# A change to a kernel

A Trainium2 kernel in raw Bass. Each change is traced through the code before it is run; then its result is given, and at the end why.

## The inputs

From the reference program:

~~~python
D_MODEL = 1024
BATCH = 1
SEQ = 512
DEPTH = 1
DEC_BATCH = 8
DEC_SEQ = 16
PAST_LEN = 128
CHUNK = 64
Q_BLOCK = 128
N_MIXERS = 2
SB_HEADS = 16
SB_HEAD_DIM = D_MODEL // SB_HEADS
RW_HEAD_DIM = 64
RW_HEADS = D_MODEL // RW_HEAD_DIM
DECAY_LORA = 64
AAA_LORA = 64
GATE_LORA = 160
N_EXPERTS = 16
N_GROUPS = 4
EXPERTS_PER_GROUP = N_EXPERTS // N_GROUPS
TOP_K = 2
D_EXPERT = 512
NORM_EPS = 1e-6
LNX_EPS = 64e-5
kernel_name = 'hybrid_stickbreak_rwkv7_grouped_moe_stream_step'
_drawn_inputs = setup_inputs
def setup_inputs(seed: int = 0) -> dict:
    key = jax.random.key(seed)
    ks = iter(jax.random.split(key, 48))
    f32 = jnp.float32
    nrm = lambda shape, scale: jax.random.normal(next(ks), shape, f32) * scale
    D = D_MODEL
    return {
        'x_prompt': nrm((BATCH, SEQ, D), 1.0),
        'x_sample': nrm((DEC_BATCH, DEC_SEQ, D), 1.0),
        'cache_sb_k': nrm((DEC_BATCH, PAST_LEN, SB_HEADS, SB_HEAD_DIM), 1.0),
        'cache_sb_v': nrm((DEC_BATCH, PAST_LEN, SB_HEADS, SB_HEAD_DIM), 1.0),
        'state_rw_wkv': nrm((DEC_BATCH, RW_HEADS, RW_HEAD_DIM, RW_HEAD_DIM), 0.5),
        'state_rw_shift': nrm((DEC_BATCH, 1, D), 1.0),
        'c_prompt': nrm((BATCH, D), 1.0),
        'c_sample': nrm((DEC_BATCH, D), 1.0),
        'ada_w': nrm((DEPTH, D, 6 * D), 0.5 * D ** -0.5),
        'ada_b': nrm((DEPTH, 6 * D), 0.02),
        'norm_mix_g': 1.0 + nrm((DEPTH, D), 0.02),
        'norm_ffn_g': 1.0 + nrm((DEPTH, D), 0.02),
        'final_norm_g': 1.0 + nrm((D,), 0.02),
        'sb_w_qkv': nrm((D, 3 * D), D ** -0.5),
        'sb_w_o': nrm((D, D), D ** -0.5),
        'rw_mu': jax.random.uniform(next(ks), (6, D), f32, 0.0, 1.0),
        'rw_w_r': nrm((D, D), D ** -0.5),
        'rw_w_k': nrm((D, D), D ** -0.5),
        'rw_w_v': nrm((D, D), D ** -0.5),
        'rw_w0': jax.random.uniform(next(ks), (D,), f32, -5.0, 0.0),
        'rw_w1': nrm((D, DECAY_LORA), D ** -0.5),
        'rw_w2': nrm((DECAY_LORA, D), 0.5 * DECAY_LORA ** -0.5),
        'rw_a0': nrm((D,), 0.3),
        'rw_a1': nrm((D, AAA_LORA), D ** -0.5),
        'rw_a2': nrm((AAA_LORA, D), 0.5 * AAA_LORA ** -0.5),
        'rw_g1': nrm((D, GATE_LORA), D ** -0.5),
        'rw_g2': nrm((GATE_LORA, D), GATE_LORA ** -0.5),
        'rw_k_k': 0.85 + nrm((D,), 0.02),
        'rw_k_a': 1.0 + nrm((D,), 0.02),
        'rw_r_k': nrm((RW_HEADS, RW_HEAD_DIM), 0.1),
        'rw_lnx_g': 1.0 + nrm((D,), 0.02),
        'rw_lnx_b': nrm((D,), 0.02),
        'rw_w_o': nrm((D, D), D ** -0.5),
        'router_w': nrm((D, N_EXPERTS), D ** -0.5),
        'router_bias': nrm((N_EXPERTS,), 0.01),
        'exp_w_gate': nrm((DEPTH, N_EXPERTS, D, D_EXPERT), D ** -0.5),
        'exp_w_up': nrm((DEPTH, N_EXPERTS, D, D_EXPERT), D ** -0.5),
        'exp_w_down': nrm((DEPTH, N_EXPERTS, D_EXPERT, D), D_EXPERT ** -0.5),
    }
def setup_inputs(seed=0):
    import zlib
    import numpy as np
    out = dict(_drawn_inputs(seed))
    spreads = {}
    factors = {'norm_mix_g': 3.01, 'final_norm_g': 2.883}
    for name, (base, spread) in spreads.items():
        noise = np.random.default_rng([zlib.crc32(name.encode()), seed]).standard_normal(out[name].shape)
        drawn = base * np.exp(spread * noise) if base else spread * noise
        out[name] = __import__('jax').numpy.asarray(drawn.astype(out[name].dtype))
    for name, factor in factors.items():
        out[name] = (out[name] * factor).astype(out[name].dtype)
    return out
~~~

## The kernel

This version passes the check below. Parts that the changes do not touch are left out, as marked.

~~~python
from contextlib import ExitStack
import concourse.bass as bass
from concourse import mybir
F32 = mybir.dt.float32
I32 = mybir.dt.int32
BF16 = mybir.dt.bfloat16
F32R = mybir.dt.float32r
ALU = mybir.AluOpType
ACT = mybir.ActivationFunctionType
AX_X = mybir.AxisListType.X
P = 128
D = 1024
KD = D // P
SEQ = 512
NS = 8
SS = 16
NSAM = NS * SS
PAST = 128
TOK = SEQ + NSAM
NT = TOK // P
NTP = SEQ // P
NC = 1 + NS
H = 16
HD = 64
NPAIR = H // 2
CW = 32
NG4 = P // CW
ADW = 512
BIAS_ROW = CW - 1
NE = 16
NGRP = 4
EPG = NE // NGRP
# ... lines 33 to 38 stand in the diff
        build(nc, io, ctx)
def build(nc, io, ctx):
    def sb(name, shape, dt=F32, c=ctx):
        return c.enter_context(nc.sbuf_tensor(name, shape, dt))
    def next_place():
        return -(-nc.sbuf_base // 32) * 32
    def sem(name):
        return ctx.enter_context(nc.semaphore(name))
    x_tok = sb("x_tok", [P, NT, D])
    h_T_at = next_place()
    h_T = sb("h_T", [P, KD, TOK])
    ident = sb("ident", [P, P])
# ... lines 51 to 62 left out
    phase_a = ExitStack()
    o_T_at = next_place()
    o_T = sb("o_T", [P, NPAIR, TOK], c=phase_a)
# ... lines 66 to 68 left out
    ada_w = sb("ada_w", [P, 3, KD, ADW], c=phase_a)
# ... lines 70 to 74 left out
    o_hi = nc.alloc_sbuf_tensor_at("o_hi", [P, NPAIR, TOK], F32R, offset=w_pair_at, align_bytes=32)
    wo_lo = nc.alloc_sbuf_tensor_at("wo_lo", [P, NPAIR, D], F32R, offset=ada_w_at + 4 * KD * ADW, align_bytes=32)
    wo_hi = nc.alloc_sbuf_tensor_at("wo_hi", [P, NPAIR, D // 2], F32R, offset=ada_w_at, align_bytes=32)
# ... lines 78 to 80 left out
    past_v = sb("past_v", [P, NS, P], c=phase_a)
    past_kT_at = next_place()
    past_kT = sb("past_kT", [P, NS, P], c=phase_a)
    q_T = sb("q_T", [P, TOK], c=phase_a)
    k_T = sb("k_T", [P, TOK], c=phase_a)
# ... lines 86 to 122 stand in the diff
    MAX_SLOTS = NE + 2 * TOK // P - 1
    exp_w = sb("exp_w", [P, 2, 3 * 4096])
    gate2 = sb("gate2", [P, 2, D])
# ... lines 126 to 154 left out
    base = sb("base", [P, NE])
# ... lines 156 to 185 left out
    UK = KD // RING
# ... lines 187 to 218 left out
    def zero_rows(n):
        return zeros[:, :].unsqueeze(1).to_broadcast([P, 2 * n, D // 2])
    z = ctx.enter_context(nc.psum_tensor("z", [P, ZC], F32))
    fill_ps = ctx.enter_context(nc.psum_tensor("fill_ps", [P, 2, 512], F32))
# ... lines 223 to 233 stand in the diff
    cv_v = io["cache_sb_v"].rearrange("s k h d -> k s (h d)")
    wo_v = io["sb_w_o"].rearrange("(k p) n -> p k n", p=P)
    xp_v = io["x_prompt"].rearrange("b (t p) d -> p (b t) d", p=P)
# ... lines 237 to 243 left out
    c_loaded = sem("c_loaded")
    x_loaded = sem("x_loaded")
    ada_loaded = [sem(f"ada_loaded{i}") for i in range(4)]
    wqkv_loaded = [sem(f"w{c}_loaded") for c in "qkv"]
    past_k_loaded = sem("past_k_loaded")
    past_v_loaded = sem("past_v_loaded")
    wo_loaded = sem("wo_loaded")
    kv_stored = sem("kv_stored")
    y_stored = sem("y_stored")
    consts_set = sem("consts_set")
    small_dve = sem("small_dve")
    small_act = sem("small_act")
    silu_sig = sem("silu_sig")
# ... lines 257 to 270 left out
    mod_T_mm = sem("mod_T_mm")
    ada_mm = sem("ada_mm")
    ada_kept = sem("ada_kept")
# ... lines 274 to 295 stand in the diff
    exp_loaded = [sem(f"{c}_loaded") for c in ("gate", "up", "down")]
    x_slot_loaded = sem("x_slot_loaded")
# ... lines 298 to 310 left out
    o_hi_ready = sem("o_hi_ready")
    o_lo_ready = sem("o_lo_ready")
    wo_hi_ready = sem("wo_hi_ready")
# ... lines 314 to 407 left out
        first = next_of(0)
# ... lines 409 to 422 left out
        before = next_of(m, -1)
        sp.wait_ge(lo_ready, units_before(m) + 2 * RING + KS)
        sp.nop(nofuse=True)
        sp.wait_ge(exp_loaded[2], 16 * (m + 1))
        sp.nop(nofuse=True)
        load_down(sp, *before, range(0, KS), exp_loaded[2])
        sp.wait_ge(down_ready, m)
        sp.nop(nofuse=True)
        load_down(sp, *before, range(KS, KF), last_down_loaded)
        sp.wait_ge(x_slot_loaded, 16 * m)
        sp.nop(nofuse=True)
# ... lines 434 to 445 left out
        more = {} if cond is None else {"cond": cond}
        dst = exp_w[:, bass.ds(b, 1), i * 4096:(i + 1) * 4096].rearrange("p b (k f) -> p b k f", f=(FE, FE, D)[i])
        src = io[("exp_w_gate", "exp_w_up", "exp_w_down")[i]][0].rearrange("e (p k) f -> p e k f", p=P)
        sp.dma_start(dst, src[:, bass.ds(e, 1)], **more).then_inc(exp_loaded[i], 16)
    def load_down(sp, e, cond, ks, done):
        dst = exp_w[:, bass.ds(e % 2, 1), 8192 + ks[0] * D:8192 + ks[0] * D + len(ks) * D].rearrange("p b (k f) -> p b k f", f=D)
        src = io["exp_w_down"][0].rearrange("e (p k) f -> p e k f", p=P)
# ... lines 453 to 466 left out
    def phase_b_pool(pool):
# ... lines 468 to 476 left out
        pool.affine_select(out=before_b[:, :], in_=before_b[:, :], compare_op=ALU.is_gt, fill=0.0, base=0,
                           pattern=[[1, P]], channel_multiplier=-1).then_inc(consts_b, 1)
# ... lines 479 to 501 left out
        for i, first in enumerate((-2.0 * P, -1.0 * P, -2.0 * P - 1.0)):
# ... lines 503 to 527 left out
        pool.nop(nofuse=True)
        pool.wait_ge(y_slot_stored, 16 * (m + 1))
        pool.nop(nofuse=True)
# ... lines 531 to 537 left out
        pool.nop(nofuse=True)
        pool.wait_ge(y_slot_stored, 16 * (m + 2))
        pool.nop(nofuse=True)
        gather_early(TILES[2:])
        for t in TILES:
            pool.indirect_dma_start(out=late_y[:, t, :], out_offset=None, in_=slots_out[:, :],
                                    in_offset=bass.IndirectOffsetOnAxis(ap=fetch_i[:, t, 1:2], axis=0)
                                    ).then_inc(gathered[t], 16)
    def rms(act, src, dst, done, count):
        act.activation(sq_tmp[:, :], src, ACT.Square, accum_out=dst).then_inc(sq_ready, 1)
# ... lines 548 to 553 stand in the diff
        for k in range(NPAIR):
            if k < NPAIR - 1:
# ... lines 556 to 558 left out
            act.activation(wo_hi[:, k, :], w_o[:, k, D // 2:D], ACT.Copy).then_inc(wo_hi_ready, 1)
        last = NT - 1
# ... lines 561 to 707 left out
    def rest_of_wo(dve, c, k):
        cols = slice(c * D // 2, (c + 1) * D // 2)
        dve.wait_ge(wo_hi_ready, c * NPAIR + k + 1)
        dve.tensor_tensor(wo_lo[:, k, cols], w_o[:, k, cols], wo_hi[:, k, :].bitcast(F32),
                          ALU.subtract).then_inc(wo_lo_ready, 1)
# ... lines 713 to 725 left out
        cols = slice(c * D // 2, (c + 1) * D // 2)
# ... lines 727 to 974 left out
    def project_out(pe, q, ks=range(NPAIR)):
        def acc(lhsT, rhs, start=False, stop=False):
            return pe.matmul(proj_ps(q), lhsT, rhs, start=start, stop=stop, skip_group_check=True)
        c, t = divmod(q, NT)
        if 2 <= q < 4:
            pe.wait_ge(rows_kept_act, 2)
        elif 4 <= q < 6:
            pe.wait_ge(rows_kept, 4)
        elif q >= 6:
            pe.wait_ge(proj_kept, q - 3)
        toks = slice(t * P, (t + 1) * P)
        for k in ks:
            if t == 0:
                pe.wait_ge(wo_lo_ready, c * NPAIR + k + 1)
                if c == 0:
                    pe.wait_ge(o_lo_ready, k + 1)
            acc(o_hi[:, k, toks], wo_hi[:, k, :], start=(k == 0))
            acc(o_hi[:, k, toks], wo_lo[:, k, 512 * c:512 * c + 512])
            mm = acc(o_lo[:, k, toks], wo_hi[:, k, :], stop=(k == NPAIR - 1))
            if q == NT - 1 and k < NPAIR - 1:
                mm.then_inc(wo_used, 1)
        if NPAIR - 1 in ks:
            mm.then_inc(proj_ready, 1)
# ... lines 998 to 1004 left out
    def phase_b_pe(pe):
        def acc(out, lhsT, rhs, start=False, stop=False):
            return pe.matmul(out, lhsT, rhs, start=start, stop=stop, skip_group_check=True)
        def spread(r):
            kind, part = r // 2, r % 2
            for c in range(2):
# ... lines 1011 to 1015 left out
                else:
                    mm = acc(out, sel_tok_r[:, part, :].bitcast(F32), mod_rows[:, j, :], start=True, stop=True)
            mm.then_inc(rows_mm, 1)
        pe.wait_ge(ada_kept, 4 + NPAIR)
        pe.wait_ge(bias_loaded, 16)
# ... lines 1021 to 1027 stand in the diff
        spread(3)
        project_out(pe, 0, range(NPAIR - 2, NPAIR))
        project_out(pe, 1, range(NPAIR - 2, NPAIR))
# ... lines 1031 to 1034 left out
        def turn_h2(u, ks=range(KD)):
# ... lines 1036 to 1219 left out
    FILLS = 9
# ... lines 1221 to 1225 left out
    def _(sp):
# ... lines 1227 to 1243 left out
        def store_pair(p):
            sp.wait_ge(fill_kept, (p + 1) * FILLS)
            c = bass.ds(p * P, P)
            sp.dma_start(kp_v[:, :, c], k_tok[:, 0:NTP, :]).then_inc(kv_stored, 16)
            sp.dma_start(vp_v[:, :, c], v_tok[:, 0:NTP, :]).then_inc(kv_stored, 16)
            sp.dma_start(ks_v[:, c], k_tok[:, NTP, :]).then_inc(kv_stored, 16)
            sp.dma_start(vs_v[:, c], v_tok[:, NTP, :]).then_inc(kv_stored, 16)
        load_pair(0, True)
        sp.dma_start(past_v[:, :, :], cv_v[:, :, 0:P]).then_inc(past_v_loaded, 16)
        sp.wait_ge(ada_mm, 1)
# ... lines 1254 to 1276 stand in the diff
    def _(pool):
# ... lines 1278 to 1293 stand in the diff
                               base=-CW * g, pattern=[[-1, NC]], channel_multiplier=1).then_inc(consts_set, 1)
            pool.affine_select(out=sel_tok[:, 0, :], in_=sel_tok[:, 0, :], compare_op=ALU.not_equal, fill=1.0,
                               base=-CW * g, pattern=[[0, P]], channel_multiplier=1).then_inc(consts_set, 1)
            pool.affine_select(out=sel_tok[:, 1, :], in_=sel_tok[:, 1, :], compare_op=ALU.not_equal, fill=1.0,
                               base=-CW * g - 1, pattern=[[-1, NS], [0, SS]],
                               channel_multiplier=1).then_inc(consts_set, 1)
# ... lines 1300 to 1326 stand in the diff
        act.wait_ge(c_loaded, 80)
        act.activation(c_tmp[0:NC, :], c_rows[0:NC, :], ACT.Sigmoid).then_inc(silu_sig, 1)
# ... lines 1329 to 1341 left out
        act.wait_ge(ada_mm, 3)
        split_w(0, [0])
        for k in range(KD):
            act.wait_ge(hT_ready, k + 1)
            act.activation(h_hi[:, k, 0:SEQ], h_T[:, k, 0:SEQ], ACT.Copy).then_inc(h_hi_ready, 1)
        split_w(0, [1, 2])
# ... lines 1348 to 1383 stand in the diff
            act.wait_ge(o_ready, p + 1)
            act.activation(o_T[:, bass.ds(p, 1), 0:SEQ], zb(0).unsqueeze(1), ACT.Copy)
            act.activation(o_T[:, bass.ds(p, 1), SEQ:TOK], zb(1, 0, P).unsqueeze(1), ACT.Copy).then_inc(o_kept, 1)
            if split:
                split_w(p + 2)
            if last:
                for k in (NPAIR - 2, NPAIR - 1):
                    act.wait_ge(o_kept, k + 2)
                    act.activation(o_hi[:, k, :], o_T[:, k, :], ACT.Copy).then_inc(o_hi_ready, 1)
# ... lines 1393 to 1398 left out
    def _(dve):
        dve.wait_ge(silu_sig, 1)
        dve.tensor_tensor(c_rows[0:NC, :], c_rows[0:NC, :], c_tmp[0:NC, :], ALU.mult).then_inc(silu_ready, 1)
        dve.wait_ge(setup_T, 1)
        dve.wait_ge(consts_set, 8)
        dve.tensor_copy(c_T[:, :, 0:NC], fill_ps[:, 0, 0:KD * NC].rearrange("p (k c) -> p k c", c=NC)).then_inc(setup_T_used, 1)
# ... lines 1405 to 1412 stand in the diff
            dve.wait_ge(ada_mm, j + 1)
            dve.tensor_copy(mod_rows[:, j, :], fill_ps[:, 1, :]).then_inc(ada_kept, 1)
        dve.wait_ge(mod_T_mm, 1)
        dve.tensor_tensor(mod_T[:, :, :], fill_ps[:, 0, 0:2 * KD * NC].rearrange("p (k c) -> p k c", c=NC),
                          ada_bT[:, 0:2 * KD].unsqueeze(2).to_broadcast([P, 2 * KD, NC]), ALU.add).then_inc(small_dve, 1)
# ... lines 1418 to 1438 left out
        def keep(p, f):
            dve.wait_ge(fill_ready, p * FILLS + fill_place(f) + 1)
            src = zb(4) if f == 8 else fill_ps[:, f % 2, :]
            blocks = src.rearrange("p (s k) -> p s k", k=P)
            if f == 0:
                ins = dve.tensor_scalar(q_T[:, 0:SEQ], src, SCALE, None, ALU.mult)
            elif f == 1:
                ins = dve.tensor_copy(k_T[:, 0:SEQ], src)
            elif f == 2:
                ins = dve.tensor_copy(v_T[:, :], src)
            elif f == 3:
                ins = dve.tensor_copy(qkv_s[:, :, :], blocks[:, 0:3])
            elif f < 6:
                ins = dve.tensor_copy(past_kT[:, 4 * (f - 4):4 * (f - 4) + 4, :], blocks)
            elif f == 6:
                dve.tensor_copy(k_tok[:, NTP, :], qkv_s[:, 1, :])
                ins = dve.tensor_copy(k_tok[:, 0:NTP, :], blocks)
            elif f == 7:
                dve.tensor_copy(v_tok[:, NTP, :], qkv_s[:, 2, :])
# ... lines 1458 to 1463 stand in the diff
        for a in range(2):
            ks = slice(4 * a, 4 * a + 4)
            hs = h_T[:, ks, SEQ:TOK]
            dve.wait_ge(xsT_ready, KD + 1 + a)
            for k in range(4 * a, 4 * a + 4):
                hv = h_T[:, k, SEQ:TOK].rearrange("p (s q) -> p s q", q=SS)
                src = zb(2 + a, 128 * (k % 4), 128 * (k % 4) + 128).rearrange("p (s q) -> p s q", q=SS)
# ... lines 1471 to 1478 left out
        dve.tensor_tensor(h_lo[:, :, SEQ:TOK], h_T[:, :, SEQ:TOK], h_hi[:, :, SEQ:TOK].bitcast(F32),
                          ALU.subtract).then_inc(h_lo_ready, 1)
        def keep_slice(p, src):
            dve.wait_ge(ada_mm, p + 5)
            dve.tensor_copy(mod_rows[:, bass.ds(p, 1), :], src.unsqueeze(1)).then_inc(ada_kept, 1)
# ... lines 1484 to 1552 stand in the diff
                split_w(p + 2)
        for f in (1, 2, 3, 4, 5, *LATE_FILLS):
            keep(0, f)
        dve.tensor_copy(zero_f[:, :], eps1[:, :]).then_inc(o_kept, 1)
        split_w(1)
        dve.wait_ge(consts_set, 11 + 3 * NG4)
# ... lines 1559 to 1565 stand in the diff
    def _(pe):
        def ada_slice(src, out):
            for k in range(KD):
                g = k % NG4
                mm = pe.matmul(out[CW * g:CW * g + CW, :], c_T[:, k, :], src[:, k, :],
                               start=(k < NG4), stop=(k >= NG4), skip_group_check=True)
            return mm
# ... lines 1573 to 1604 left out
        def project(p, f, first=False):
            out = fill_ps[:, f % 2, :]
            if f == 0 and not first:
                pe.wait_ge(fill_kept, p * FILLS - 1)
            elif f == 1 and not first:
                pe.wait_ge(fill_kept, p * FILLS)
# ... lines 1611 to 1617 stand in the diff
            if f < 3:
                pe.wait_ge(wp_lo_ready, 3 * p + f + 1)
                for k in range(KD):
                    if first and f == 0:
# ... lines 1622 to 1637 left out
            elif f < 8:
                src = (k_T, v_T)[f - 6]
# ... lines 1640 to 1642 left out
            mm.then_inc(fill_ready, 1)
        def acc(out, lhsT, rhs, start=False, stop=False):
# ... lines 1645 to 1738 stand in the diff
            transposes([xs[NTP][:, k * P:(k + 1) * P] for k in range(4 * a, 4 * a + 4)],
                       zb(2 + a)).then_inc(xsT_ready, 1)
        for f in (1, 2, 3, 4, 5, *LATE_FILLS):
# ... lines 1742 to 1748 stand in the diff
        "norm_mix_g", "norm_ffn_g", "final_norm_g", "sb_w_qkv", "sb_w_o", "router_w", "router_bias",
        "exp_w_gate", "exp_w_up", "exp_w_down"]
_OUTS = {"y_prompt": (1, SEQ, D), "y_sample": (NS, SS, D), "k_prompt": (1, SEQ, H, HD), "v_prompt": (1, SEQ, H, HD),
         "k_sample": (NS, SS, H, HD), "v_sample": (NS, SS, H, HD)}
def kernel(**inputs):
# ... lines 1754 to 1758 left out
    for name in _INS:
        a = _np.ascontiguousarray(inputs[name])
        arrays[f"in_{name}"] = a
        io[name] = nc.dram_tensor(f"in_{name}", a.shape, mybir.dt.from_np(a.dtype), kind="ExternalInput").ap()
    for name, shape in _OUTS.items():
        io[name] = nc.dram_tensor(f"out_{name}", shape, F32, kind="ExternalOutput").ap()
# ... lines 1765 to 1768 left out
~~~

## The check

Each version is built for the chip and then run in the instruction-level simulator with its race detector on. The run must end, and the outputs must be finite and agree with the reference within bounds. A version can fail by a data race, a semaphore race, a deadlock, NaN or inf, wrong values, a read of memory that it has not written, or a refusal by the build. The simulator fills memory that was never written with NaN and refuses most reads of bytes that still belong to an earlier tile.

## Change 1, to the kernel above

~~~diff
--- before.py
+++ after.py
@@ -33,6 +33,7 @@
 FE = 512
 KF = FE // P
 EPS = 1e-6
+HIDDEN = -1e30
 SCALE = HD ** -0.5
 def stream_step(nc, io):
     with ExitStack() as ctx:
@@ -86,37 +87,27 @@
     v_T_at = next_place()
     v_T = sb("v_T", [P, SEQ], c=phase_a)
     qkv_s = sb("qkv_s", [P, 3, P], c=phase_a)
-    sb("sums_end", [P, P], c=phase_a)
     k_tok = sb("k_tok", [P, NT, P], c=phase_a)
     v_tok = sb("v_tok", [P, NT, P], c=phase_a)
-    ntri_at = next_place()
-    ntri = sb("ntri", [P, P], c=phase_a)
-    ntri_r = nc.alloc_sbuf_tensor_at("ntri_r", [P, P], F32R, offset=ntri_at, align_bytes=32)
-    nones_at = next_place()
-    nones = sb("nones", [P, P], c=phase_a)
-    nones_r = nc.alloc_sbuf_tensor_at("nones_r", [P, P], F32R, offset=nones_at, align_bytes=32)
+    hidden = sb("hidden", [P, 4, P], BF16, c=phase_a)
+    ident_b = sb("ident_b", [P, P], BF16, c=phase_a)
+    q_eo = sb("q_eo", [P, 2, P], c=phase_a)
     zeros = sb("zeros", [P, D // 2], c=phase_a)
     c_T = sb("c_T", [P, KD, CW], c=phase_a)
     ZC = 6 * 512
     ZH = ZC // 2
-    SELF = 2048 + 256
-    PAST_AT = SELF + P
     ew_at = next_place()
     ew_t = sb("ew_t", [P, ZC], c=phase_a)
-    ew_sp = sb("ew_sp", [P, ZC], c=phase_a)
+    ew_a = sb("ew_a", [P, ZC], c=phase_a)
     ew_w = sb("ew_w", [P, ZC], c=phase_a)
-    sp_hi = nc.alloc_sbuf_tensor_at("sp_hi", [P, ZC], F32R, offset=ew_at, align_bytes=32)
-    sp_lo = nc.alloc_sbuf_tensor_at("sp_lo", [P, ZC], F32R, offset=ew_at + 8 * ZC, align_bytes=32)
     rows_lo = nc.alloc_sbuf_tensor_at("rows_lo", [P, 6, ADW], F32R, offset=mod_rows_at, align_bytes=32)
     rows_hi = nc.alloc_sbuf_tensor_at("rows_hi", [P, 6, ADW], F32R, offset=ew_at, align_bytes=32)
-    sp_sums = nc.alloc_sbuf_tensor_at("sp_sums", [P, 2, 4 * P], F32, offset=v_T_at, align_bytes=32)
-    sums_lo = nc.alloc_sbuf_tensor_at("sums_lo", [P, 2, 4 * P], F32R, offset=v_T_at, align_bytes=32)
-    sums_hi = nc.alloc_sbuf_tensor_at("sums_hi", [P, 2, 4 * P], F32R, offset=past_kT_at, align_bytes=32)
+    ada_w11 = nc.alloc_sbuf_tensor_at("ada_w11", [P, KD, ADW], F32, offset=h_T_at, align_bytes=32)
     ada_w3 = nc.alloc_sbuf_tensor_at("ada_w3", [P, KD, ADW], F32, offset=ew_at + 4 * (ZC + 2 * D), align_bytes=32)
     c_rows = mod_rows[:, 6:8, :].rearrange("p a n -> p (a n)")
     c_tmp = mod_rows[:, 4:6, :].rearrange("p a n -> p (a n)")
     in_rows = v_T[0:64, 0:P]
-    xs = [ew_t[:, 0:1024], ew_t[:, 1024:2048], ew_t[:, 2048:3072], ew_sp[:, 0:1024], ew_sp[:, 1024:2048]]
+    xs = [ew_t[:, 0:1024], ew_t[:, 1024:2048], ew_t[:, 2048:3072], ew_a[:, 0:1024], ew_a[:, 1024:2048]]
     x_sq = o_T[:, :, :].rearrange("p k n -> p (k n)")[:, 0:D]
     w_o = ada_w[:, 1:3, :, :].rearrange("p a k n -> p (a k n)").rearrange("p (k n) -> p k n", n=D)
     phase_a.close()
@@ -223,11 +214,15 @@
     turned_pick = z[:, 2048:2048 + NT * P]
     def zb(b, a=0, e=512):
         return z[:, 512 * b + a:512 * b + e]
-    def blocks_of(buf, first, step, n):
-        lo = first - first % step
-        return buf[:, lo:lo + step * n].rearrange("p (n c) -> p n c", c=step)[:, :, first % step:first % step + P]
-    def two_of(buf, first, step):
-        return bass.AP(tensor=buf, offset=first, ap=[[ZC, P], [step, 2], [1, P]])
+    def backwards(buf, first, n):
+        return bass.AP(tensor=buf, offset=first + n - 1, ap=[[ZC, P], [-1, n]])
+    Q_ROWS = (896, 0, 512, 1024)
+    PAST_ROWS = 256
+    SEGMENTS = ((1024, 512), (512, 384), (896, P), (0, 256), (256, 256))
+    K_ROWS = (0, 512, 1024, 896)
+    SELF_T, PAST_T = 1280, 1408
+    TURNS = tuple((K_ROWS[kb] + P * (qt - kb), Q_ROWS[qt] + P * kb) for kb in range(NTP) for qt in range(kb, NTP)) \
+        + ((SELF_T, PAST_ROWS + P), (PAST_T, PAST_ROWS))
     ada_v = io["ada_w"].rearrange("o (k p) n -> p (o k) n", p=P)
     qkv_v = io["sb_w_qkv"].rearrange("(k p) n -> p k n", p=P)
     ck_v = io["cache_sb_k"].rearrange("s k h d -> k s (h d)")
@@ -274,22 +269,15 @@
     z_ready = sem("z_ready")
     fill_ready = sem("fill_ready")
     fill_kept = sem("fill_kept")
-    abs_ready = sem("abs_ready")
-    exp_ready = sem("exp_ready")
-    ln_ready = sem("ln_ready")
-    sp_ready = sem("sp_ready")
-    sp_masked = sem("sp_masked")
-    keep_sum = sem("keep_sum")
-    sp_hi_ready = sem("sp_hi_ready")
-    sp_lo_ready = sem("sp_lo_ready")
-    sums_ready = sem("sums_ready")
-    sums_hi_ready = sem("sums_hi_ready")
-    sums_lo_ready = sem("sums_lo_ready")
-    tri_ready = sem("tri_ready")
+    hidden_set = sem("hidden_set")
+    left_ready = sem("left_ready")
+    take_ready = sem("take_ready")
+    scanned = sem("scanned")
+    ident_b_ready = sem("ident_b_ready")
     sel_ready = sem("sel_ready")
-    logw_ready = sem("logw_ready")
     w_ready = sem("w_ready")
-    w_masked = sem("w_masked")
+    wT_mm = sem("wT_mm")
+    wT_kept = sem("wT_kept")
     o_ready = sem("o_ready")
     o_kept = sem("o_kept")
     rows_loaded = sem("rows_loaded")
@@ -548,6 +536,7 @@
         act.wait_ge(sq_ready, count)
         act.activation(dst, dst, ACT.Sqrt, scale=1.0 / D, bias=eps1[:, 0:1]).then_inc(done, 1)
     def phase_b_act(act):
+        act.wait_ge(wo_loaded, 32)
         for r, dst in ((1, gate1), (3, shift2)):
             act.wait_ge(rows_mm, r + 1)
             act.activation(dst[:, 1, :], pair_ps(r), ACT.Copy).then_inc(rows_kept_act, 1)
@@ -1021,7 +1010,8 @@
         pe.wait_ge(sel_ready, 1)
         spread(0)
         spread(1)
-        project_out(pe, 1, range(3, NPAIR - 2))
+        project_out(pe, 0, range(4, NPAIR - 2))
+        project_out(pe, 1, range(NPAIR - 2))
         pe.wait_ge(o_kept, 1 + NPAIR)
         spread(2)
         pe.wait_ge(rows_kept, 1)
@@ -1254,23 +1244,25 @@
         sp.dma_start(ada_w[:, 0], ada_v[:, :, 4 * ADW:5 * ADW]).then_inc(ada_loaded[0], 16)
         sp.dma_start(slots_out_z[:, 0:2, :], zero_rows(1)).then_inc(y_slot_stored, 16)
         load_pair(1, False)
-        def serve_pair(p, more, w_o_too=False):
+        def serve_pair(p, more, last_loads=False):
             sp.dma_start(slots_in_z[:, bass.ds(p * 2 * ZIN, 2 * ZIN), :], zero_rows(ZIN)).then_inc(zeros_stored, 16)
             sp.dma_start(slots_out_z[:, bass.ds(p * 2 * ZOUT + 2, 2 * ZOUT), :], zero_rows(ZOUT)).then_inc(zeros_stored, 16)
             store_pair(p)
             if more:
                 load_pair(p + 2, False)
+            if last_loads:
+                sp.wait_ge(fill_ready, (NPAIR - 1) * FILLS + 4)
+                sp.dma_start(w_o[:, :, 0:D // 2], wo_v[:, :, 0:D // 2]).then_inc(wo_loaded, 16)
+                sp.dma_start(ada_w11[:, :, :], ada_v[:, :, 11 * ADW:12 * ADW]).then_inc(ada_loaded[0], 16)
+                sp.dma_start(w_o[:, :, D // 2:D], wo_v[:, :, D // 2:D]).then_inc(wo_loaded, 16)
             sp.wait_ge(o_ready, p + 1)
             sp.dma_start(past_v[:, :, :], cv_v[:, :, bass.ds((p + 1) * P, P)]).then_inc(past_v_loaded, 16)
-            if w_o_too:
-                sp.wait_ge(fill_ready, NPAIR * FILLS)
-                sp.dma_start(w_o[:, 0:NPAIR // 2], wo_v[:, 0:NPAIR // 2]).then_inc(wo_loaded, 16)
-            sp.wait_ge(ada_mm, p + 5)
-            sp.dma_start(ada_w[:, 0], ada_v[:, :, bass.ds((p + 5) * ADW, ADW)]).then_inc(ada_loaded[0], 16)
+            if not last_loads:
+                sp.wait_ge(ada_mm, p + 5)
+                sp.dma_start(ada_w[:, 0], ada_v[:, :, bass.ds((p + 5) * ADW, ADW)]).then_inc(ada_loaded[0], 16)
         with sp.Fori(0, NPAIR - 2) as p:
             serve_pair(p, True)
-        serve_pair(NPAIR - 2, False, w_o_too=True)
-        sp.dma_start(w_o[:, NPAIR // 2:NPAIR], wo_v[:, NPAIR // 2:NPAIR]).then_inc(wo_loaded, 16)
+        serve_pair(NPAIR - 2, False, last_loads=True)
         store_pair(NPAIR - 1)
         phase_b_sync(sp)
     @block.gpsimd
@@ -1278,16 +1270,16 @@
         pool.memset(ident[:, :], 0.0).then_inc(consts_set, 1)
         pool.memset(sum_sel[:, :], 0.0).then_inc(consts_set, 1)
         pool.memset(sel_tok[:, :, :], 0.0).then_inc(consts_set, 1)
-        pool.memset(ntri[:, :], -1.0).then_inc(consts_set, 1)
-        pool.memset(nones[:, :], -1.0).then_inc(consts_set, 1)
+        pool.memset(hidden[:, :, :], 0.0).then_inc(consts_set, 1)
+        pool.memset(q_eo[:, :, :], 0.0).then_inc(consts_set, 1)
         pool.memset(eps1[:, :], EPS).then_inc(consts_set, 1)
         pool.memset(zeros[:, :], 0.0).then_inc(consts_set, 1)
         pool.memset(c_T[:, :, :], 0.0).then_inc(consts_set, 1)
         pool.wait_ge(consts_set, 8)
         pool.affine_select(out=ident[:, :], in_=ident[:, :], compare_op=ALU.not_equal, fill=1.0, base=0,
                            pattern=[[-1, P]], channel_multiplier=1).then_inc(consts_set, 1)
-        pool.affine_select(out=ntri[:, :], in_=ntri[:, :], compare_op=ALU.is_ge, fill=0.0, base=0,
-                           pattern=[[-1, P]], channel_multiplier=1).then_inc(consts_set, 1)
+        pool.affine_select(out=hidden[:, 0:2, :], in_=hidden[:, 0:2, :], compare_op=ALU.is_gt, fill=HIDDEN, base=0,
+                           pattern=[[0, 2], [-1, P]], channel_multiplier=1).then_inc(consts_set, 1)
         for g in range(NG4):
             pool.wait_ge(consts_set, 10 + 3 * g)
             pool.affine_select(out=sum_sel[:, :], in_=sum_sel[:, :], compare_op=ALU.not_equal, fill=1.0,
@@ -1300,27 +1292,14 @@
         pool.wait_ge(consts_set, 10 + 3 * NG4)
         pool.affine_select(out=sel_tok[:, :, :], in_=sel_tok[:, :, :], compare_op=ALU.not_equal, fill=1.0,
                            base=-BIAS_ROW, pattern=[[0, 2], [0, P]], channel_multiplier=1).then_inc(consts_set, 1)
-        def causal(buf, half):
-            for first, step, n in (((0, 512, 3), (1408, 512, 1)), ((1536, 384, 2), (2048, 256, 4)))[half]:
-                v = buf[:, first:first + P] if n == 1 else blocks_of(buf, first, step, n)
-                last = pool.affine_select(out=v, in_=v, compare_op=ALU.is_gt, fill=0.0, base=0,
-                                          pattern=[[0, n], [1, P]] if n > 1 else [[1, P]], channel_multiplier=-1)
-            return last
-        def mask(buf, ready, done, p):
-            pool.wait_ge(ready, 2 * p + 1)
-            pool.nop(nofuse=True)
-            causal(buf, 0).then_inc(done, 1)
-            pool.wait_ge(ready, 2 * p + 2)
-            pool.nop(nofuse=True)
-            causal(buf, 1).then_inc(done, 1)
-            pool.wait_ge(done, 3 * p + 2)
-            pool.nop(nofuse=True)
-            v = blocks_of(buf, SELF, 512, 2).rearrange("p a (s q) -> p a s q", s=NS)
-            pool.affine_select(out=v, in_=v, compare_op=ALU.is_ge, fill=0.0, base=0,
-                               pattern=[[0, 2], [-SS, NS], [0, SS]], channel_multiplier=1).then_inc(done, 1)
-        with pool.Fori(0, NPAIR) as p:
-            mask(ew_sp, sp_ready, sp_masked, p)
-            mask(ew_w, w_ready, w_masked, p)
+        pool.affine_select(out=hidden[:, 3, :], in_=hidden[:, 3, :], compare_op=ALU.is_gt, fill=HIDDEN, base=0,
+                           pattern=[[-1, P]], channel_multiplier=1).then_inc(hidden_set, 1)
+        pool.wait_ge(hidden_set, 1)
+        own = hidden[:, 3, :].rearrange("p (s j) -> p s j", s=NS)
+        pool.affine_select(out=own, in_=own, compare_op=ALU.is_ge, fill=HIDDEN, base=SS - 1,
+                           pattern=[[SS, NS], [0, SS]], channel_multiplier=-1).then_inc(hidden_set, 1)
+        for k in range(NPAIR):
+            rest_of_wo(pool, 0, k)
         phase_b_pool(pool)
     @block.scalar
     def _(act):
@@ -1348,36 +1327,35 @@
         act.wait_ge(hT_ready, KD + 2 * KD)
         act.activation(h_hi[:, :, SEQ:TOK], h_T[:, :, SEQ:TOK], ACT.Copy).then_inc(h_hi_ready, 1)
         split_w(1)
+        act.preload_act_table(ACT.Sigmoid)
         def attend(p, split, last=False):
-            halves = (slice(0, ZH), slice(ZH, ZC))
+            heads = (slice(0, ZH), slice(ZH, ZC))
+            def round_o(ks):
+                for k in ks:
+                    act.activation(o_hi[:, k, :], o_T[:, k, :], ACT.Copy).then_inc(o_hi_ready, 1)
+            def round_wo(ks):
+                for k in ks:
+                    act.activation(wo_hi[:, k, :], w_o[:, k, 0:D // 2], ACT.Copy).then_inc(wo_hi_ready, 1)
             if last:
                 act.wait_ge(fill_ready, NPAIR * FILLS)
                 act.wait_ge(o_kept, NPAIR - 1)
-                for k in range(NPAIR - 2):
-                    act.activation(o_hi[:, k, :], o_T[:, k, :], ACT.Copy).then_inc(o_hi_ready, 1)
-            for i, a in enumerate(halves):
-                act.wait_ge(abs_ready, 2 * p + i + 1)
-                act.activation(ew_t[:, a], ew_t[:, a], ACT.Exp, scale=-1.0).then_inc(exp_ready, 1)
-            for i, a in enumerate(halves):
-                act.wait_ge(exp_ready, 2 * p + i + 1)
-                act.activation(ew_t[:, a], ew_t[:, a], ACT.Ln, bias=1.0).then_inc(ln_ready, 1)
-            for i, a in enumerate(halves):
-                act.wait_ge(sp_masked, 3 * p + (1, 3)[i])
-                act.activation(sp_hi[:, a], ew_sp[:, a], ACT.Copy).then_inc(sp_hi_ready, 1)
-            act.activation(sums_hi[:, :, 0:P], blocks_of(ew_sp, 2048, 512, 2), ACT.Copy).then_inc(sums_hi_ready, 1)
-            act.wait_ge(sums_ready, 3 * p + 3)
-            act.activation(sums_hi[:, :, P:4 * P], sp_sums[:, :, P:4 * P], ACT.Copy).then_inc(sums_hi_ready, 1)
+                round_o(range(2))
+                act.wait_ge(wo_loaded, 16)
+                act.wait_ge(ada_mm, 3 + NPAIR)
+                round_wo(range(2))
+            act.wait_ge(z_ready, p + 1)
+            for a in heads:
+                act.activation(ew_a[:, a], z[:, a], ACT.Sigmoid, scale=-1.0).then_inc(left_ready, 1)
+            for a in heads:
+                act.activation(ew_t[:, a], z[:, a], ACT.Sigmoid).then_inc(take_ready, 1)
             if last:
-                act.wait_ge(wo_loaded, 32)
-                act.wait_ge(ada_mm, 4 + NPAIR)
-                for k in range(NPAIR - 2):
-                    act.activation(wo_hi[:, k, :], w_o[:, k, 0:D // 2], ACT.Copy).then_inc(wo_hi_ready, 1)
-            act.wait_ge(logw_ready, p + 1)
-            for a in halves:
-                act.activation(ew_w[:, a], z[:, a], ACT.Exp).then_inc(w_ready, 1)
+                round_o(range(2, NPAIR - 2))
+                round_wo(range(2, NPAIR - 2))
+            for h, a in enumerate(heads):
+                act.wait_ge(wT_mm, 2 * p + h + 1)
+                act.activation(ew_w[:, a], z[:, a], ACT.Copy).then_inc(wT_kept, 1)
             if last:
-                for k in (NPAIR - 2, NPAIR - 1):
-                    act.activation(wo_hi[:, k, :], w_o[:, k, 0:D // 2], ACT.Copy).then_inc(wo_hi_ready, 1)
+                round_wo((NPAIR - 2, NPAIR - 1))
                 act.wait_ge(bias_loaded, 16)
                 for j in range(6):
                     act.activation(rows_hi[:, j, :], mod_rows[:, j, :], ACT.Copy).then_inc(rows_hi_ready, 1)
@@ -1405,8 +1383,7 @@
         dve.tensor_copy(ada_bT[:, :], fill_ps[:, 0, 128:128 + 6 * KD]).then_inc(setup_T_used, 1)
         dve.tensor_copy(norm_gT[:, :], fill_ps[:, 0, 128 + 6 * KD:128 + 8 * KD]).then_inc(setup_T_used, 1)
         dve.wait_ge(consts_set, 10)
-        dve.tensor_copy(ntri_r[:, :], ntri[:, :]).then_inc(tri_ready, 1)
-        dve.tensor_copy(nones_r[:, :], nones[:, :]).then_inc(tri_ready, 1)
+        dve.tensor_copy(ident_b[:, :], ident[:, :]).then_inc(ident_b_ready, 1)
         dve.wait_ge(std_ready, 1)
         dve.reciprocal(rstd[:, :], rstd[:, :]).then_inc(rstd_ready, 1)
         for j in range(4):
@@ -1458,6 +1435,10 @@
                 ins = dve.tensor_copy(v_tok[:, 0:NTP, :], blocks)
             elif f == 8:
                 dve.tensor_scalar(q_T[:, SEQ:TOK], src[:, 0:P], SCALE, None, ALU.mult)
+                for e in range(2):
+                    cols = src[:, 0:P].rearrange("p (g e i) -> p g e i", e=2, i=SS)[:, :, e, :]
+                    dst = q_eo[:, e, :].rearrange("p (g e i) -> p g e i", e=2, i=SS)[:, :, e, :]
+                    dve.tensor_scalar(dst, cols, SCALE, None, ALU.mult)
                 ins = dve.tensor_copy(k_T[:, SEQ:TOK], src[:, P:2 * P])
             ins.then_inc(fill_kept, 1)
         keep(0, 0)
@@ -1484,69 +1465,46 @@
         def rest_of_o(k):
             dve.wait_ge(o_hi_ready, k + 1)
             dve.tensor_tensor(o_lo[:, k, :], o_T[:, k, :], o_hi[:, k, :].bitcast(F32), ALU.subtract).then_inc(o_lo_ready, 1)
-        last_q = sp_sums[:, :, P:2 * P]
-        two_q = sp_sums[:, :, 2 * P:4 * P]
-        def attend(p, more, split, slice_too=True):
-            halves = (slice(0, ZH), slice(ZH, ZC))
+        def attend(p, more, split):
+            def scan(h):
+                dve.wait_ge(left_ready, 2 * p + h + 1)
+                for first, n in SEGMENTS:
+                    first += h * ZH
+                    ins = dve.tensor_tensor_scan(backwards(ew_a, first, n), backwards(ew_a, first, n), zeros[:, 0:n], 1.0,
+                                                 ALU.mult, ALU.add)
+                ins.then_inc(scanned, 1)
+            def weigh(h):
+                a, b = h * ZH, h * ZH + ZH - 1
+                dve.wait_ge(take_ready, 2 * p + h + 1)
+                dve.wait_ge(scanned, 2 * p + h + 1)
+                dve.tensor_tensor(ew_t[:, a:b], ew_t[:, a:b], ew_a[:, a + 1:b + 1], ALU.mult).then_inc(w_ready, 1)
             if not more:
-                for k in range(3):
+                for k in range(2):
                     rest_of_o(k)
-            for i, a in enumerate(halves):
-                dve.wait_ge(z_ready, 2 * p + i + 1)
-                dve.tensor_scalar(ew_t[:, a].bitcast(I32), z[:, a].bitcast(I32), 0x7FFFFFFF, None,
-                                  ALU.bitwise_and).then_inc(abs_ready, 1)
+            scan(0)
+            scan(1)
             if more:
                 keep(p + 1, 0)
-            else:
-                keep_slice(p - 1, fill_ps[:, 1, :])
-                for k in range(3, NPAIR - 2):
-                    rest_of_o(k)
-            for i, a in enumerate(halves):
-                dve.wait_ge(ln_ready, 2 * p + i + 1)
-                dve.scalar_tensor_tensor(out=ew_sp[:, a], in0=z[:, a], scalar=0.0, in1=ew_t[:, a],
-                                         op0=ALU.max, op1=ALU.add).then_inc(sp_ready, 1)
+            weigh(0)
             if more:
                 keep(p + 1, 1)
-            dve.wait_ge(sp_hi_ready, 2 * p + 1)
-            dve.tensor_tensor(sp_lo[:, halves[0]], ew_sp[:, halves[0]], sp_hi[:, halves[0]].bitcast(F32),
-                              ALU.subtract).then_inc(sp_lo_ready, 1)
-            dve.wait_ge(sp_masked, 3 * p + 3)
-            dve.tensor_tensor(last_q, blocks_of(ew_sp, 2048 + P, 512, 2), blocks_of(ew_sp, 1408, 512, 2),
-                              ALU.add).then_inc(sums_ready, 1)
-            dve.tensor_tensor(two_q[:, :, 0:P], blocks_of(ew_sp, 1024 + P, 512, 2), blocks_of(ew_sp, 2048, 512, 2),
-                              ALU.add).then_inc(sums_ready, 1)
-            dve.wait_ge(sums_ready, 3 * p + 1)
-            dve.tensor_tensor(two_q[:, :, P:2 * P], blocks_of(ew_sp, 1024 + 2 * P, 512, 2), last_q,
-                              ALU.add).then_inc(sums_ready, 1)
-            dve.wait_ge(sp_hi_ready, 2 * p + 2)
-            dve.tensor_tensor(sp_lo[:, halves[1]], ew_sp[:, halves[1]], sp_hi[:, halves[1]].bitcast(F32),
-                              ALU.subtract).then_inc(sp_lo_ready, 1)
-            dve.wait_ge(sums_hi_ready, 2 * p + 1)
-            dve.tensor_tensor(sums_lo[:, :, 0:P], blocks_of(ew_sp, 2048, 512, 2), sums_hi[:, :, 0:P].bitcast(F32),
-                              ALU.subtract).then_inc(sums_lo_ready, 1)
-            dve.wait_ge(sums_hi_ready, 2 * p + 2)
-            dve.tensor_tensor(sums_lo[:, :, P:4 * P], sp_sums[:, :, P:4 * P], sums_hi[:, :, P:4 * P].bitcast(F32),
-                              ALU.subtract).then_inc(sums_lo_ready, 1)
+            weigh(1)
             if more:
-                dve.wait_ge(logw_ready, p + 1)
                 for f in (2, 3, 4, 5, 8):
                     keep(p + 1, f)
-            if not more:
+                dve.wait_ge(kv_stored, 64 * (p + 1))
+                dve.wait_ge(o_ready, p + 1)
+                for f in (6, 7):
+                    keep(p + 1, f)
+                keep_slice(p, zb(3))
+            else:
                 keep_slice(p, fill_ps[:, 1, :])
-                for k in range(NPAIR):
-                    rest_of_wo(dve, 0, k)
+                for k in range(2, NPAIR - 2):
+                    rest_of_o(k)
                 for j in range(6):
                     dve.wait_ge(rows_hi_ready, j + 1)
                     dve.tensor_tensor(rows_lo[:, j, :], mod_rows[:, j, :], rows_hi[:, j, :].bitcast(F32),
                                       ALU.subtract).then_inc(rows_lo_ready, 1)
-            if more:
-                dve.wait_ge(kv_stored, 64 * (p + 1))
-                dve.wait_ge(o_ready, p + 1)
-                for f in (6, 7):
-                    keep(p + 1, f)
-                if slice_too:
-                    keep_slice(p, zb(5))
-            else:
                 for k in (NPAIR - 2, NPAIR - 1):
                     rest_of_o(k)
             if split:
@@ -1559,7 +1517,7 @@
         dve.tensor_copy(sel_tok_r[:, :, :], sel_tok[:, :, :]).then_inc(sel_ready, 1)
         with dve.Fori(0, NPAIR - 2) as p:
             attend(p, True, True)
-        attend(NPAIR - 2, True, False, slice_too=False)
+        attend(NPAIR - 2, True, False)
         attend(NPAIR - 1, False, False)
         phase_b_dve(dve)
     @block.tensor
@@ -1611,7 +1569,7 @@
             elif f == 8:
                 out = zb(4)
                 if not first:
-                    pe.wait_ge(w_ready, 2 * p)
+                    pe.wait_ge(wT_kept, 2 * p)
                 pe.wait_ge(fill_kept, p * FILLS + 4)
             elif f >= 2:
                 pe.wait_ge(fill_kept, p * FILLS + f - 1)
@@ -1645,94 +1603,85 @@
             return pe.matmul(out, lhsT, rhs, start=start, stop=stop, skip_group_check=True)
         def acc(out, lhsT, rhs, start=False, stop=False):
             return pe.matmul(out, lhsT, rhs, start=start, stop=stop, skip_group_check=True)
-        def scores(p, slices):
+        def scores(p):
             pe.wait_ge(fill_kept, p * FILLS + 7)
             pe.wait_ge(o_kept, p + 1)
-            def score(h, bank, a, k, queries, start):
+            def score(h, at, queries, keys, start=False):
                 d = slice(HD * h, HD * h + HD)
-                n = queries.stop - queries.start
-                return acc(zb(bank + h, a, a + n), k[d], q_T[d, queries], start=start)
+                at += h * ZH
+                return acc(z[:, at:at + keys.stop - keys.start], q_T[d, queries], k_T[d, keys], start=start)
             for h in range(2):
-                score(h, 0, 0, k_T[:, 0:P], slice(0, SEQ), True)
+                score(h, Q_ROWS[3], slice(3 * P, SEQ), slice(0, SEQ), True)
             for h in range(2):
-                score(h, 2, 0, k_T[:, P:2 * P], slice(P, SEQ), True)
+                score(h, Q_ROWS[2], slice(2 * P, 3 * P), slice(0, 3 * P), True)
             for h in range(2):
-                mm = score(h, 2, 384, k_T[:, 3 * P:4 * P], slice(3 * P, SEQ), False)
+                score(h, Q_ROWS[0], slice(0, P), slice(0, P))
+            pe.wait_ge(ada_kept, p + 4)
+            for h in range(2):
+                score(h, Q_ROWS[1], slice(P, 2 * P), slice(0, 2 * P), True)
+            for h in range(2):
+                score(h, PAST_ROWS + P, slice(SEQ, TOK), slice(SEQ, TOK))
+            for e in range(2):
+                for g in range(NG4):
+                    for h in range(2):
+                        d, at, own = slice(HD * h, HD * h + HD), h * ZH + PAST_ROWS, slice(CW * g, CW * g + CW)
+                        acc(z[own, at:at + P], q_eo[d, e, own], past_kT[d, 2 * g + e, :])
+            pe.wait_ge(ident_b_ready, 1)
+            pe.wait_ge(hidden_set, 2)
+            for h in range(2):
+                for at, lo, hi in ((Q_ROWS[3] + 3 * P, 0, 1), (Q_ROWS[2] + 2 * P, 0, 2), (Q_ROWS[1] + P, 1, 4)):
+                    at += h * ZH
+                    mm = acc(z[:, at:at + P * (hi - lo)], ident_b[:, :],
+                             hidden[:, lo:hi, :].rearrange("p a n -> p (a n)"), stop=True)
             mm.then_inc(z_ready, 1)
-            pe.wait_ge(ada_kept, slices)
-            for h in range(2):
-                score(h, 4, 0, k_T[:, 2 * P:3 * P], slice(2 * P, SEQ), True)
-            for h in range(2):
-                score(h, 4, 256, k_T[:, SEQ:TOK], slice(SEQ, TOK), False)
-            for s in range(NS):
-                for h in range(2):
-                    mm = score(h, 4, 384 + SS * s, past_kT[:, s, :], slice(SEQ + SS * s, SEQ + SS * (s + 1)), False)
-            mm.then_inc(z_ready, 1)
-        def keep_sums(p):
-            pe.wait_ge(tri_ready, 2)
-            for b in range(6):
-                if b % 3 == 0:
-                    pe.wait_ge(sp_lo_ready, 2 * p + 1 + b // 3)
-                acc(zb(b), ntri_r[:, :], sp_hi[:, 512 * b:512 * b + 512])
-                acc(zb(b), ntri_r[:, :], sp_lo[:, 512 * b:512 * b + 512])
-            for sp in (sp_hi, sp_lo):
-                for h in range(2):
-                    acc(two_of(z, 2048 + 512 * h + P, PAST_AT - 2048 - P), nones_r[:, :],
-                        two_of(sp, 1408 + 512 * h, SELF - 1408))
-            for h in range(2):
-                acc(zb(h, P, 2 * P), nones_r[:, :].bitcast(F32), ew_sp[:, 1024 + 512 * h:1024 + 512 * h + P])
-            pe.wait_ge(sums_lo_ready, 2 * p + 2)
-            for h in range(2):
-                for sums in (sums_hi, sums_lo):
-                    acc(zb(h, 2 * P, 4 * P), nones_r[:, :], sums[:, h, 2 * P:4 * P])
-                    mm = acc(zb(2 + h, P, 3 * P), nones_r[:, :], sums[:, h, 0:2 * P], stop=(h == 1))
-            mm.then_inc(logw_ready, 1)
+        def turn_w(p, h):
+            pe.wait_ge(w_ready, 2 * p + h + 1)
+            for dst, src in TURNS:
+                mm = pe.transpose(z[:, h * ZH + dst:h * ZH + dst + P], ew_t[:, h * ZH + src:h * ZH + src + P], ident[:, :])
+            mm.then_inc(wT_mm, 1)
         def values(p):
-            pe.wait_ge(w_masked, 3 * p + 3)
+            pe.wait_ge(wT_kept, 2 * p + 2)
             pe.wait_ge(fill_kept, (p + 1) * FILLS)
             pe.wait_ge(past_v_loaded, 16 * (p + 1))
             for kb in range(NTP):
                 for h in range(2):
-                    src = (512 * h, 1024 + 512 * h, 2048 + 512 * h, 1408 + 512 * h)[kb]
+                    src = h * ZH + K_ROWS[kb]
                     n = SEQ - kb * P
                     acc(z[HD * h:HD * h + HD, kb * P:SEQ], v_tok[:, kb, HD * h:HD * h + HD],
                         ew_w[:, src:src + n], start=(kb == 0))
             for h in range(2):
                 acc(z[HD * h:HD * h + HD, 512:640], v_tok[:, NTP, HD * h:HD * h + HD],
-                    ew_w[:, SELF + 512 * h:SELF + 512 * h + P], start=True)
+                    ew_w[:, h * ZH + SELF_T:h * ZH + SELF_T + P], start=True)
             for s in range(NS):
                 for h in range(2):
-                    c = PAST_AT + 512 * h + SS * s
+                    c = h * ZH + PAST_T + SS * s
                     mm = acc(z[HD * h:HD * h + HD, 512 + SS * s:512 + SS * (s + 1)],
                              past_v[:, s, HD * h:HD * h + HD], ew_w[:, c:c + SS])
             mm.then_inc(o_ready, 1)
-        def modulate(p, out):
+        def modulate(p, src, out):
             pe.wait_ge(ada_loaded[0], 16 * (p + 2))
-            ada_slice(ada_w[:, 0], out).then_inc(ada_mm, 1)
-        def attend(p, more, slice_too=True):
-            scores(p, p + 4 if more else p + 3)
+            ada_slice(src, out).then_inc(ada_mm, 1)
+        def attend(p, more):
+            scores(p)
             if more:
                 for f in range(3):
                     project(p + 1, f)
-            else:
-                pe.wait_ge(fill_kept, NPAIR * FILLS)
-                modulate(p - 1, fill_ps[:, 1, :])
-                pe.wait_ge(ada_kept, p + 4)
-                modulate(p, fill_ps[:, 1, :])
-            keep_sums(p)
-            if more:
+                turn_w(p, 0)
+                turn_w(p, 1)
                 for f in (3, 4, 5, 8):
                     project(p + 1, f)
-            else:
-                project_out(pe, 0, range(NPAIR - 2))
-                pe.wait_ge(ada_kept, 4 + NPAIR)
-                project_out(pe, 1, range(3))
-            values(p)
-            if more:
+                values(p)
                 for f in (6, 7):
                     project(p + 1, f)
-            if more and slice_too:
-                modulate(p, zb(5))
+                modulate(p, ada_w[:, 0], zb(3))
+                return
+            pe.wait_ge(fill_kept, NPAIR * FILLS)
+            project_out(pe, 0, range(2))
+            modulate(p, ada_w11, fill_ps[:, 1, :])
+            turn_w(p, 0)
+            turn_w(p, 1)
+            project_out(pe, 0, range(2, 4))
+            values(p)
         project(0, 0, first=True)
         for a in range(2):
             pe.wait_ge(hT_ready, 3 + a)
@@ -1742,7 +1691,7 @@
             project(0, f, first=True)
         with pe.Fori(0, NPAIR - 2) as p:
             attend(p, True)
-        attend(NPAIR - 2, True, slice_too=False)
+        attend(NPAIR - 2, True)
         attend(NPAIR - 1, False)
         phase_b_pe(pe)
 _INS = ["x_prompt", "x_sample", "cache_sb_k", "cache_sb_v", "c_prompt", "c_sample", "ada_w", "ada_b",
~~~

### Trace

1. Hunks in order.
 - `HIDDEN` added. `ntri`, `nones`, `sp_*` and `sums_*` removed. `hidden`, `ident_b`, `q_eo` and `ada_w11` (at `h_T_at`) added. `ew_sp` becomes `ew_a`.
 - `backwards`, `Q_ROWS`, `SEGMENTS`, `K_ROWS` and `TURNS` added; semaphores replaced.
 - `phase_b_act` first waits `wo_loaded` 32. `phase_b_pe` takes more of `project_out`.
 - SP: `w_o` is loaded by column halves with slice 11 between them, after `fill_ready` 67.
 - Pool: masks are built once, then `rest_of_wo(pool, 0, k)`.
 - ACT: Sigmoid of both signs, then copies of the turned weights.
 - DVE: `scan`, `weigh`, `q_eo` in `keep` 8.
 - PE: new `scores` (queries on partitions), `turn_w`, `values` addresses, and `modulate` into `zb(3)`.

2. Do the scores cover z, and do the start flags keep partial sums? Per head there are 1536 columns. q3 takes 1024..1535, q2 512..895, q0 896..1023, q1 0..255, past 256..383 and self 384..511. In bank 1, q2 starts and q0 follows without start. In bank 0, q1 starts, then self and past come without start. The Trainium skill's PSUM page says start clears the whole bank's bits and a later unflagged write overwrites where they are clear. Past for g=0 adds e=0 and e=1 over rows 0..31, with zero queries in the rows of the other sample. The sums hold.

3. Do the mask adds land correctly? `hidden` blocks 0 and 1 are strict causal, 2 is zero and 3 is self. Column 1408 gets block 0 (q3 diagonal). Columns 768..1023 get blocks 0,1 (q2 and q0 diagonals). Columns 128..511 get blocks 1,2,3 (q1 diagonal, past, self). No write crosses a bank. Block 3 keeps key < query and `16s+15-p >= 0`, so only the query's own sample survives. A product 0 * -1e30 is 0, so no NaN arises.

4. Does the reverse scan give the right weight? `left` = sigmoid(-z) is multiplied from the last key down, and `weigh` takes `ew_t[i] * ew_a[i+1]`. At a segment's last column the neighbour belongs to another segment, but that column is a hidden diagonal or self column, where take = 0, so the finite product is 0. Column 1535 is not multiplied and is already 0. Past column 383 takes `ew_a[384]`, the self product, as intended since segment (256, 256) joins them.

5. Turned blocks: kb=0 goes to 0..511 from columns 896, 0, 512, 1024. kb=1 goes to 512..895, kb=2 to 1024..1279 and kb=3 to 896; self is 1280 and past 1408. That is 12 blocks, the full 1536, and `values` reads the same places.

6. Do z reuses collide? `turn_w(p,h)` waits `w_ready`, which follows `take_ready` for that head, so ACT has finished reading banks 3h..3h+2. Fill 8 writes bank 4 after `pe.wait_ge(wT_kept, 2 * p)` with p already p+1, so both copies are done. `modulate` into `zb(3)` comes after `values`, which waited for both copies. The next scores touch bank 3 only after `pe.wait_ge(ada_kept, p + 4)`. At p=0 that is 4; at p=7 it is 11, which `keep_slice(6, zb(3))` supplies.

7. Reuse of `ew_a`, `ew_t`, `ew_w`: ACT's first write for p+1 follows `z_ready` p+2, issued by PE after it waited both `w_ready` values of p, so `weigh` has finished. Take for p+1 follows the transposes. `wT_mm` for p+1 follows `values(p)`. `q_eo` is rewritten only after a fill that PE completed behind `scores(p)`. These close.

8. `w_o` and `wo_hi`: `wo_hi` lies on `ada_w[:, 0]`. `modulate(6)` raises `ada_mm` to 11 and ACT waits 3+8 = 11. `ada_w11` lies on `h_T`, 16 KiB within 20 KiB. Fill 67 is pair 7's f=3, the last fill that reads h by the printed order 0,1,2,3,4,5,8. Part of what else shares the `ada_w[:, 1:3]` bytes is in left-out lines.

9. Deadlock in the last pair? ACT needs `fill_ready` 72, `o_kept` 7, `wo_loaded` and `ada_mm` 11, all produced by pair 6 and SP. It then rounds two blocks, which feeds Pool and lets PE's `project_out(pe, 0, range(2))` go on. DVE does its two o blocks before `scan`. SP needs `fill_ready` 67 before waiting `o_ready` 7. No cycle. On `wo_lo_ready`, DVE's c=1 increments follow `wo_hi` rewrites that wait `wo_used`, after Pool's eight.

10. Which increments can meet `act.wait_ge(wo_loaded, 16)`? SP issues the first half `.then_inc(wo_loaded, 16)`, then slice 11, then the second half `.then_inc(wo_loaded, 16)`, with no wait between them. The Trainium skill's DMA page says a DMA's semaphore is counted up by up to 16 engines that finish independently, that completion is not FIFO per issuing engine, and that two in-flight DMAs on one semaphore can satisfy a wait before the first has landed. So 16 can consist partly of second-half increments while ACT reads `w_o[:, k, 0:512]`. The old code waited only for the total, 32. The new wait for 32 in `phase_b_act` comes after these reads.

11. The same question for `ada_loaded[0]`. Slice 0 gives 16, slice 4 gives 32, and `serve_pair(p)` gives 16(p+3), so slice 10 (p=5) brings 128. `modulate(6)` waits 16*8 = 128. Slice 11 used to be issued after `ada_mm` 12 at the earliest by its formula's chain. Correction: the old slice 11 load sat in `serve_pair(6)` behind `sp.wait_ge(ada_mm, p + 5)` = 11, so after `modulate(6)`. Now that wait is skipped and slice 11 is gated only by `fill_ready` 67, reached by `project(7, 3)` before PE reaches `modulate(6)`. Nothing on SP waits for slice 10 to land. Its increments and slice 11's can mix below 128, so the wait at `modulate(6)` is ambiguous too.

12. Do the printed lines elsewhere protect such counts? `sp.wait_ge(exp_loaded[2], 16 * (m + 1))` stands before the next `load_down` on that semaphore. The two new places lack such a guard.

13. Weighing: the arithmetic, banks and buffer reuse hold. The two unguarded partial waits of steps 10 and 11 do not. Slice 10/11 on `ada_loaded[0]` is met first in program order, then `wo_loaded`. The forecast is a semaphore race, with the related unordered read of `w_o` as a possible other label. A pass remains possible if the simulator treats one queue's DMAs as completing in order.

Verdict before the run: it fails with a semaphore race (chance of passing: 32 in 100).

### Result

The version failed with a semaphore race.

~~~text
SemaphoreRace: PE (I-3342) waits for semaphore $102 ada_loaded0 >= 128, which can be met by SP (I-173) (incremented it to 128) and also by SP (I-185) (incremented it to 144): on hardware the wait may pass after either.
~~~

## Trying a fix

Step 11 found this: I-173 is slice 10's load, reaching 128; I-185 is slice 11's, reaching 144; PE's I-3342 is the wait in `modulate(6)`. SP must see 128 before issuing slice 11. Step 10's `wo_loaded` slip is mended likewise, at 16.

~~~diff
--- before.py
+++ after.py
@@ -1254,5 +1254,7 @@
                 sp.wait_ge(fill_ready, (NPAIR - 1) * FILLS + 4)
                 sp.dma_start(w_o[:, :, 0:D // 2], wo_v[:, :, 0:D // 2]).then_inc(wo_loaded, 16)
+                sp.wait_ge(ada_loaded[0], 16 * (p + 2))
                 sp.dma_start(ada_w11[:, :, :], ada_v[:, :, 11 * ADW:12 * ADW]).then_inc(ada_loaded[0], 16)
+                sp.wait_ge(wo_loaded, 16)
                 sp.dma_start(w_o[:, :, D // 2:D], wo_v[:, :, D // 2:D]).then_inc(wo_loaded, 16)
             sp.wait_ge(o_ready, p + 1)
~~~

With p = 6 the first wait is for 128, so slice 11's increments follow all those that PE counted; the second wait does the same for ACT's 16. Both loads awaited are already issued by SP, and nothing stands between them and completion, so no deadlock should follow. The remaining risk is a fault hidden so far: aliases of `w_o` or `h_T`, or the score layout, resting on left-out lines. A pass is likelier than not. Chance of passing: 80 in 100.

The patched version passed the check.

The pass confirms the waits on SP as a cure in the simulator; the patched version was not run on a chip. The `wo_loaded` wait was not tested alone. "SP must see 128" is too strong: a semaphore of slice 11's own would also do. Given up is the overlap of slices 10 and 11 and of the two `w_o` halves in flight; the column halves and the early slice 11 stay.

## Why change 1 failed

The Trainium skill's "DMA: Bandwidth & Descriptors" has up to 16 engines finish independently, so a partial total is sound only if later increments come after the wait or after those it counted. Before the change, `sp.wait_ge(ada_mm, p + 5)` gave the first order, and in the printed lines `wo_loaded` was awaited only in full. In the failing version PE could read a partly stale `ada_w[:, 0]` on hardware (inferred, not run).

The trace in hindsight. The trace's forecast was right, and step 11 decided it. Two slips. Step 11 first said slice 11 came "after `ada_mm` 12 at the earliest"; the value is 11, as its own correction states. Step 9 said all of ACT's needs are "produced by pair 6 and SP"; `o_kept` 7 is one from `zero_f` plus six from pairs 0 to 5.

Step 8's last h-reading fill and step 9's `wo_used` rest on left-out lines. Step 10's second fault, the `wo_loaded` wait for 16 with two halves in flight, is not in the message, which names only the `ada_loaded[0]` wait. The patched version does not have it: SP issues the second half only after `wo_loaded` is 16.

To carry over. When a DMA is issued earlier by dropping the wait before it, or a wait is lowered to a partial total, check every wait for a partial total on that semaphore: if the earlier DMA may still be in flight when the later one is issued, that total does not show that the earlier DMA's data has landed.
